# A change to a kernel

A Trainium2 kernel in raw Bass. Each change is traced through the code before it is run; then its result is given, and at the end why.

## The inputs

From the reference program:

~~~python
D_MODEL = 1024
BATCH = 1
SEQ = 512
DEPTH = 1
DEC_BATCH = 8
DEC_SEQ = 1
PAST_LEN = 256
PAGE_SIZE = 128
SSD_EXPAND = 2
D_INNER = SSD_EXPAND * D_MODEL
SSD_HEAD_DIM = 64
SSD_HEADS = D_INNER // SSD_HEAD_DIM
SSD_GROUPS = 4
SSD_HPG = SSD_HEADS // SSD_GROUPS
SSD_STATE = 128
SSD_CONV = 4
SSD_CONV_DIM = D_INNER + 2 * SSD_GROUPS * SSD_STATE
SSD_CHUNK = 128
NSA_HEADS = 16
NSA_KV_HEADS = 4
NSA_GQ = NSA_HEADS // NSA_KV_HEADS
NSA_HEAD_DIM = 64
CMP_LEN = 32
CMP_STRIDE = 16
CMP_RATIO = CMP_LEN // CMP_STRIDE
CMP_HIDDEN = 2 * NSA_HEAD_DIM
SEL_BLOCK = 64
SEL_TOPN = 16
SEL_FORCE = 1.0e4
WINDOW = 512
QUERY_BLOCK = 128
MEM_TOKENS = 256
MEM_HEADS = 4
MEM_HEAD_DIM = 256
D_FF = 2816
FFN_CONV = 3
ROPE_THETA = 10000.0
EPS = 1e-6
N_BRANCH = 3
IN_SIZES = (D_INNER, SSD_CONV_DIM, SSD_HEADS, NSA_HEADS * NSA_HEAD_DIM,
            6 * NSA_KV_HEADS * NSA_HEAD_DIM, 3 * NSA_HEADS, MEM_HEADS * MEM_HEAD_DIM,
            N_BRANCH * D_MODEL)
D_IN_PROJ = sum(IN_SIZES)
~~~

The reference program's inputs, by name, type and shape:

~~~text
x_prompt: float32 [1, 512, 1024]
x_sample: float32 [8, 1, 1024]
cache_nsa_cmp_k: float32 [1, 20, 128, 4, 64]
cache_nsa_cmp_v: float32 [1, 20, 128, 4, 64]
cache_nsa_sel_k: float32 [1, 20, 128, 4, 64]
cache_nsa_sel_v: float32 [1, 20, 128, 4, 64]
state_nsa_win_k: float32 [1, 8, 256, 4, 64]
state_nsa_win_v: float32 [1, 8, 256, 4, 64]
state_ssd_conv: float32 [1, 8, 3, 3072]
state_ssd: float32 [1, 8, 32, 64, 128]
cache_mem_k: float32 [1, 8, 256, 4, 256]
cache_mem_v: float32 [1, 8, 256, 4, 256]
state_ffn_conv: float32 [1, 8, 2, 5632]
page_table: int32 [8, 2]
mem_prompt: float32 [1, 256, 1024]
norm_mix: float32 [1, 1024]
w_in: float32 [1, 1024, 11856]
b_merge: float32 [1, 3, 1024]
ssd_conv_w: float32 [1, 4, 3072]
ssd_conv_b: float32 [1, 3072]
ssd_dt_bias: float32 [1, 32]
ssd_a_log: float32 [1, 32]
ssd_d: float32 [1, 32]
ssd_norm: float32 [1, 2048]
w_ssd_o: float32 [1, 2048, 1024]
nsa_q_norm: float32 [1, 64]
nsa_k_norm: float32 [1, 3, 64]
cmp_k_pe: float32 [1, 32, 64]
cmp_k_w1: float32 [1, 2048, 128]
cmp_k_w2: float32 [1, 128, 64]
cmp_v_pe: float32 [1, 32, 64]
cmp_v_w1: float32 [1, 2048, 128]
cmp_v_w2: float32 [1, 128, 64]
w_nsa_o: float32 [1, 1024, 1024]
mem_norm: float32 [1, 1024]
w_mem_kv: float32 [1, 1024, 2048]
mem_q_norm: float32 [1, 256]
mem_k_norm: float32 [1, 256]
w_mem_o: float32 [1, 1024, 1024]
w_out: float32 [1, 1024, 1024]
norm_ffn: float32 [1, 1024]
w_up: float32 [1, 1024, 5632]
ffn_conv_w: float32 [1, 3, 5632]
ffn_conv_b: float32 [1, 5632]
w_down: float32 [1, 2816, 1024]
~~~

## The kernel

This version passes the check below. Parts that the changes do not touch are left out, as marked.

~~~python
from contextlib import ExitStack
import numpy as np
import concourse.bass as bass
from concourse import mybir
F32 = mybir.dt.float32
F32R = mybir.dt.float32r
I32 = mybir.dt.int32
ACT = mybir.ActivationFunctionType
ALU = mybir.AluOpType
AX_X = mybir.AxisListType.X
P = 128
D_MODEL = 1024
SEQ = 512
DEC = 8
COLS = SEQ + DEC
PAST = 256
PAGE = 128
PAGES = PAST // PAGE
KC = D_MODEL // P
TT = SEQ // P
D_INNER = 2048
DI = D_INNER // P
SSD_HEADS = 32
# ... lines 24 to 29 left out
HEADS = 16
KV = 4
GQ = HEADS // KV
HD = 64
CMP_LEN = 32
CMP_STRIDE = 16
NCP = SEQ // CMP_STRIDE - 1
NCS = PAST // CMP_STRIDE - 1
# ... lines 38 to 45 left out
ROWS = DEC * HEADS
DIAG = P + HEADS
PROMPT = slice(0, SEQ)
SAMPLE = slice(SEQ, COLS)
class Order:
    def __init__(self, eng, sem):
        self.eng, self.sem, self.base, self.n = eng, sem, 0, 0
# ... lines 53 to 55 left out
    def settle(self):
        self.eng.wait_ge(self.sem, self.base + self.n)
    def enter(self, i, per, first=0):
# ... lines 59 to 63 left out
class Stage:
    taken = []
    def __init__(self, nc, ctx):
        self.nc, self.ctx = nc, ctx
    def sb(self, name, shape, dt=F32):
        return self.ctx.enter_context(self.nc.sbuf_tensor(name, shape, dt))
    def ps(self, name, shape):
        return self.ctx.enter_context(self.nc.psum_tensor(name, shape, F32))
    def sem(self, name):
        sem = self.nc.alloc_semaphore(name)
        Stage.taken.append(sem)
        return sem
    @staticmethod
    def retire_semaphores(nc):
        nc.clear_and_free_semaphores(Stage.taken)
        Stage.taken.clear()
        nc.all_engine_barrier()
# ... lines 81 to 89 left out
    def __init__(self, s, name, w_dram, raw=None, rings_of=None):
        self.w, self.kin, self.tiles = w_dram, w_dram.shape[2], w_dram.shape[0]
# ... lines 92 to 98 left out
        self.landed = [s.sem(f"{name}_landed{u}") for u in range(2)]
        self.high, self.low, self.used = s.sem(name + "_high"), s.sem(name + "_low"), s.sem(name + "_used")
        self.begun = False
    def begin(self, block, rings_from=None):
        @block.sync
        def _(sp):
            if rings_from is not None:
                sp.wait_ge(rings_from.low, rings_from.total)
            for b in range(2):
                self.load_piece(sp, 0, b)
        @block.gpsimd
        def _(pool):
            for b in range(2):
                self.write_low_of(pool, 0, b)
# ... lines 113 to 118 left out
    def load_piece(self, sp, i, b):
        t, j = b // self.per, b % self.per
        n = self.chunks(j)
        src = self.w[bass.ds(i * 2 + t, 1), :, j * KC:j * KC + n].rearrange("a p k m -> (a p) k m")
        sp.dma_start(self.raw[:, b % 2, 0:n], src).then_inc(self.landed[b % 2], 16)
    def chunks(self, j):
        return min(KC, self.kin - j * KC)
    def load(self, sp):
        for b in range(2 if self.begun else 0, 2 * self.per):
            if b >= 2:
                sp.wait_ge(self.low, b - 1)
            self.load_piece(sp, 0, b)
        with sp.Fori(1, self.tiles // 2) as i:
            for b in range(2 * self.per):
                sp.wait_ge(self.low, i * (2 * self.per) + (b - 1))
                self.load_piece(sp, i, b)
# ... lines 135 to 159 left out
    def multiply(self, pe, i, b, out, x, chunk, parts, start=True, stop=True):
# ... lines 161 to 189 left out
        block = ctx.enter_context(nc.Block())
        names = [n for n in c if n in d]
        @block.sync
        def _(sp):
            for n in range(2):
                half = slice(n * KC // 2, (n + 1) * KC // 2)
                sp.dma_start(x[:, half, :], d["x"][:, half, :]).then_inc(loaded, 16)
            for n in names:
                sp.dma_start(c[n][:], d[n]).then_inc(loaded, 16)
            sp.wait_ge(loaded, 16 * (2 + len(names)))
# ... lines 200 to 206 left out
        squared, summed, scaled = s.sem(name + "_squared"), s.sem(name + "_summed"), s.sem(name + "_scaled")
        act_order, normed, high, low = (s.sem(name + x) for x in ("_act", "_normed_k", "_high", "_low"))
        landed = s.sem(name + "_landed")
        block = ctx.enter_context(nc.Block())
# ... lines 211 to 213 left out
            def _(sp):
                for n in range(4):
                    sp.dma_start(src[:, n * QUARTER:(n + 1) * QUARTER, :],
                                 src_dram[:, n * QUARTER:(n + 1) * QUARTER, :]).then_inc(landed, 16)
# ... lines 218 to 238 left out
        def _(pe):
            for k in range(chunks):
                pe.wait_ge(squared, k + 1)
                for n, part in enumerate(parts):
                    w = part.stop - part.start
                    mm = pe.matmul(total[:, n, 0:w], ones[:, :], sq[:, k % 2, part], start=k == 0,
                                   stop=k == chunks - 1)
                mm.then_inc(summed, 1)
# ... lines 247 to 276 left out
        dve_order, stored, silu_done = s.sem("ssd_dve"), s.sem("ssd_stored"), s.sem("ssd_silu_done")
        block = ctx.enter_context(nc.Block())
        @block.sync
        def _(sp):
            steps.load(sp)
            sp.dma_start(conv_s[:], d["ssd_state_conv"]).then_inc(state_landed, 16)
            w.load(sp)
            sp.wait_ge(silu_done, XBC)
            sp.dma_start(d["out_p_conv"], tails[:]).then_inc(stored, 16)
            sp.dma_start(d["out_s_conv"], conv_s[:]).then_inc(stored, 16)
            sp.wait_ge(stored, 32)
        @block.gpsimd
        def _(pool):
            w.write_low(pool)
# ... lines 291 to 379 left out
        self.both = s.sb("dt_both", [H, 2, DEC])
# ... lines 381 to 388 left out
        self.dve_order, self.act_order, self.pe_order, self.ready, self.exped, self.expand_landed = (
            s.sem("dt_" + n) for n in ("dve", "act", "pe", "ready", "exped", "expand_landed"))
        self.expand = scratch
    def load(self, sp):
        sp.dma_start(self.expand, self.d["expand"]).then_inc(self.expand_landed, 16)
    def dve_all(self, dve):
        H = SSD_HEADS
        c, dt_raw, dxs, both, dtar, dts, dta = self.c, self.dt_raw, self.dxs, self.both, self.dtar, self.dts, self.dta
# ... lines 397 to 399 left out
        act_order, pe_order, ready, exped = self.act_order, self.pe_order, self.ready, self.exped
# ... lines 401 to 455 left out
        for n, src in enumerate((self.dts, self.dta)):
# ... lines 457 to 462 left out
        rows = self.dtar[:, :, 0, :]
# ... lines 464 to 475 left out
def scan(nc, d, c, xbct, zt, dxs, dtr, ec, wend, cdec, negcum, cumt, scratch):
    W = HPG * HEAD_P
    XC = W // P
    HC = DI // 2
# ... lines 480 to 515 left out
        turned, gained, gated, dve_order, made_r = (s.sem("sc_" + x) for x in (
            "turned", "gained", "gated", "dve", "made_r"))
        diag_ready, on_rows, outer, stepped, read_out = (s.sem("sc_" + x) for x in (
            "diag_ready", "on_rows", "outer", "stepped", "read_out"))
        landed, stored = [s.sem(f"sc_landed{u}") for u in range(TT)], [s.sem(f"sc_stored{u}") for u in range(TT)]
        sample_x, prompt_stored = s.sem("sc_sample_x"), s.sem("sc_prompt_stored")
        block = ctx.enter_context(nc.Block())
# ... lines 523 to 531 left out
            def copy(g, k):
                pos = slice(k * P, (k + 1) * P)
                pool.tensor_copy(bc[:, k % 2, 0, :], at(xbct, g + DI)[:, pos])
                pool.tensor_copy(bc[:, k % 2, 1, :], at(xbct, g + (DI + GROUPS))[:, pos])
                pool.tensor_copy(xs[:, k % 2], xbct[:, bass.ds(g * XC, XC), pos]).then_inc(copied, 1)
# ... lines 537 to 544 left out
                    ins = pool.tensor_tensor(diag[:, k % 2, n], c["ident"][:].unsqueeze(1).broadcast_to([P, G2, P]),
                                             xbct[:, first:first + G2, col].broadcast_to([P, G2, P]), ALU.mult)
# ... lines 547 to 769 left out
def gain_and_square(nc, c, zt, split, r, following):
    with ExitStack() as ctx:
# ... lines 772 to 774 left out
        squared, summed, act_order, gained, high, low = (s.sem("gn_" + x) for x in (
            "squared", "summed", "act", "gained", "high", "low"))
        block = ctx.enter_context(nc.Block())
# ... lines 778 to 796 left out
        def _(pe):
            for k in range(DI):
                pe.wait_ge(squared, k + 1)
                for m, part in enumerate(HALF_PARTS):
                    mm = pe.matmul(total[:, m, 0:HALF], c["ones"][:], sq[:, k % 2, part], start=k == 0,
                                   stop=k == DI - 1)
                mm.then_inc(summed, 1)
        @block.vector
        def _(dve):
            def split_chunk(k):
                dve.wait_ge(high, k + 1)
                dve.tensor_tensor(split[:, 1, k, :], zt[:, k, :], split[:, 0, k, :].bitcast(F32),
                                  ALU.subtract).then_inc(low, 1)
# ... lines 810 to 818 left out
def merge_branch(nc, d, c, name, n, w, src, kin, h, mixed, r, following=None):
    with ExitStack() as ctx:
# ... lines 821 to 824 left out
        pg = s.ps(name + "_pg", [P, 2, 2, 512])
        po = s.ps(name + "_po", [P, 2, 2, 512])
        gated, evacuated, dve_order, high, low = (s.sem(name + x) for x in (
            "_gated", "_evacuated", "_dve", "_src_high", "_src_low"))
        block = ctx.enter_context(nc.Block())
        @block.sync
        def _(sp):
            w.load(sp)
        @block.gpsimd
        def _(pool):
            w.write_low(pool)
        @block.tensor
        def _(pe):
            with pe.Fori(0, KC // 2) as i:
                for u in range(2):
# ... lines 840 to 842 left out
                    if whole:
                        pe.wait_ge(low, kin)
# ... lines 845 to 848 left out
        def _(act):
            act.preload_act_table(ACT.Sigmoid)
            bias = c["b_merge"][:, n * KC:(n + 1) * KC]
# ... lines 852 to 854 left out
            def turn(i, last):
                for u in range(2):
# ... lines 857 to 860 left out
                    act.activation(halves(gate[:, u, :]), pg[:, u, :, 0:HALF], ACT.Sigmoid,
                                   bias=bias[:, bass.ds(t, 1)]).then_inc(gated, 1)
# ... lines 863 to 884 left out
        if following is not None:
            following.begin(block)
NQ = HEADS // 2
NR = NQ + KV
CK, CV, SV = NR, NR + 2, NR + 4
# ... lines 890 to 896 stand in the diff
        sq = s.sb("nq_sq", [P, COLS])
        r = s.sb("nq_r", [P, COLS])
        n = s.sb("nq_n", [P, 2, COLS])
        t2 = s.sb("nq_t2", [P, COLS])
# ... lines 901 to 903 left out
        evacuated, stored, squared, summed, logged, scaled, normed, turned = (s.sem("nq_" + x) for x in (
# ... lines 905 to 907 left out
        block = ctx.enter_context(nc.Block())
        def turns(eng, turn):
            turn(0, (1,), (), False)
            with eng.Fori(1, NR // 2) as i:
                turn(i, (0, 1), (0, 1), False)
            turn(NR // 2, (0,), (0, 1), False)
            with eng.Fori(NR // 2 + 1, w.tiles // 2 - 1) as i:
                turn(i, (), (), False)
# ... lines 916 to 922 stand in the diff
            sp.dma_start(d["out_cmp"], qk[:, CK:CK + 4, :]).then_inc(stored, 16)
            sp.dma_start(d["out_v"], vt[:]).then_inc(stored, 16)
            sp.wait_ge(stored, 48)
        @block.gpsimd
        def _(pool):
            w.write_low(pool)
        @block.tensor
        def _(pe):
            def turn(i, norm, rotate, last):
                for u in range(2):
# ... lines 933 to 935 left out
                    if u in norm:
# ... lines 937 to 939 left out
                        mm.then_inc(summed, 1)
                    if u in rotate:
# ... lines 942 to 944 left out
                        mm.then_inc(turned, 1)
            turns(pe, turn)
        @block.scalar
        def _(act):
            act.preload_act_table_set("natural_log_exp_and_others")
            w.write_first(act)
            for name, table in tables.items():
                act.dma_start(table[:], d[name]).then_inc(tables_landed, 16)
            def turn(i, norm, rotate, last):
                for u in range(2):
                    t = i * 2 + u
                    if u in norm:
                        act.wait_ge(evacuated, t + 2)
                        act.activation(sq[:], at(qk, t - 1), ACT.Square).then_inc(squared, 1)
                    w.write_ahead(act, i, u, last)
                    if u in norm:
                        act.wait_ge(summed, t)
                        if rotate:
                            act.wait_ge(normed, t - 1)
                        act.activation(halves(r[:]), pss[:, :, 0:HALF], ACT.Ln, scale=1.0 / HD,
                                       bias=c["eps"][:, 0:1]).then_inc(logged, 1)
                        act.wait_ge(logged, t)
                        act.activation(r[:], r[:], ACT.Exp, scale=-0.5).then_inc(scaled, 1)
            turns(act, turn)
        @block.vector
        def _(dve):
            dve.memset(t2[:], 0.0).then_inc(evacuated, 2)
            dve.wait_ge(tables_landed, 16 * len(tables))
# ... lines 973 to 979 left out
            def rotate_tile(t, u):
                dve.wait_ge(normed, t + 1)
                dve.tensor_tensor(at(qk, t), n[:, u, :], c["cos"][:], ALU.mult).then_inc(times_cos, 1)
                dve.wait_ge(turned, t + 1)
                dve.tensor_tensor(halves(t2[:]), prt[:, :, 0:HALF], halves(c["sin"][:]), ALU.mult).then_inc(times_sin, 1)
                dve.wait_ge(times_sin, t + 1)
                dve.tensor_tensor(at(qk, t), at(qk, t), t2[:], ALU.add).then_inc(rotated, 1)
# ... lines 987 to 995 left out
            with dve.Fori(1, NR // 2) as i:
                turn(i, (0, 1), (0, 1), False)
            turn(NR // 2, (0,), (0, 1), False)
            for dst, first, stop in ((qk, NR // 2 + 1, SV // 2), (vt, SV // 2, w.tiles // 2)):
# ... lines 1000 to 1197 stand in the diff
    GROUPS_T = [[2, 3], [1], [0]]
    EV = 1 + 2 * len(GROUPS_T)
    PARTS = 1 + TT
    with ExitStack() as ctx:
        s = Stage(nc, ctx)
        qs = s.sb("ap_qs", [P, 2, SEQ])
# ... lines 1204 to 1214 left out
        copied, scored, shifted, exped = (s.sem("ap_" + x) for x in ("copied", "scored", "shifted", "exped"))
        scaled, scaled_w, turned, evacuated = (s.sem("ap_" + x) for x in ("scaled", "scaled_w", "turned", "evac"))
        summed, written, dve_order, pool_ready, windows = (s.sem("ap_" + x) for x in (
            "summed", "written", "dve", "pool_ready", "windows"))
        table = s.sb("ap_table", [1, DEC * PAGES], I32)
        table_landed, pages_landed = s.sem("ap_table_landed"), s.sem("ap_pages_landed")
        block = ctx.enter_context(nc.Block())
# ... lines 1222 to 1229 left out
        def _(sp):
            sp.dma_start(table[:], d["page_table"]).then_inc(table_landed, 16)
            sp.wait_ge(table_landed, 16)
            for q in range(DEC):
                for g in range(PAGES):
                    page = sp.value_load(table[0:1, q * PAGES + g:q * PAGES + g + 1], min_val=0,
                                         max_val=d["pool_sel_k"].shape[0] - 1)
                    sp.dma_start(kt_sel[:, :, q, g * PAGE:(g + 1) * PAGE],
                                 d["pool_sel_k"][bass.ds(page, 1)].rearrange("a p k n -> (a p) k n")
                                 ).then_inc(pages_landed, 16)
# ... lines 1240 to 1242 left out
            sp.wait_ge(pages_landed, 16 * DEC * PAGES)
        @block.gpsimd
        def _(pool):
            def copy(g, ch):
                pool.tensor_copy(qs[:, ch, :], at(qk, g + ch * GQ)[:, PROMPT]).then_inc(copied, 1)
            def scale(g, u):
# ... lines 1249 to 1267 left out
        def _(pe):
            ident = c["ident"]
            def score(g, u, part, first=False):
                v = g * UNITS + u
                ch, half = u // 2, slice((u % 2) * HD, (u % 2 + 1) * HD)
                if part == 0:
                    if u % 2 == 0:
                        pe.wait_ge(copied, g * 2 + (ch + 1))
                    if not first:
                        pe.wait_ge(shifted, v * 5 - 4)
# ... lines 1278 to 1438 left out
        vt = s.sb("as_vt", [P, DEC, PAGES, KV * HD])
# ... lines 1440 to 1447 left out
        table = s.sb("as_table", [1, DEC * PAGES], I32)
# ... lines 1449 to 1456 left out
        table_landed, k_landed = s.sem("as_table_landed"), s.sem("as_k_landed")
        v_landed, vw_landed = s.sem("as_v_landed"), s.sem("as_vw_landed")
        pe_order, act_order, dve_order, pool_order = (s.sem("as_" + x) for x in ("pe", "act", "dve", "pool"))
        dve_steps, shift_ready = s.sem("as_dve_steps"), s.sem("as_shift_ready")
        PE_SEL_VALUES = 6
        block = ctx.enter_context(nc.Block())
# ... lines 1463 to 1476 left out
        def _(pool):
            pool.memset(qd[:], 0.0).then_inc(pool_order, 1)
            pool.memset(pd[:], 0.0).then_inc(pool_order, 1)
# ... lines 1480 to 1600 left out
MD = D_MODEL // MEM_HEADS
HALVES = MD // P
# ... lines 1603 to 1610 left out
        evacuated, stored = s.sem("mp_evacuated"), s.sem("mp_stored")
        block = ctx.enter_context(nc.Block())
        @block.sync
        def _(sp):
            w.load(sp)
            sp.wait_ge(evacuated, 2 + 2 * MC)
            sp.dma_start(d["out_mem_v"], mkv[:, MC:2 * MC, :]).then_inc(stored, 16)
            sp.wait_ge(stored, 16)
        @block.tensor
        def _(pe):
            for first, stop, x, parts in ((0, MC, mem, (slice(0, MEM),)), (MC, turns, h, HALF_PARTS)):
                with pe.Fori(first, stop) as i:
                    for u in range(2):
                        pe.wait_ge(evacuated, i * 2 + (u + 1))
                        w.multiply(pe, i, u, lambda n: pp[:, u, n, 0:parts[n].stop - parts[n].start], x, 0, parts)
        @block.scalar
        def _(act):
            w.write_first(act)
            def turn(i, last):
                for u in range(2):
                    w.write_ahead(act, i, u, last)
            tile_loop(act, 0, turns, turn)
# ... lines 1633 to 1655 left out
        pv = s.ps("mn_pv", [P, 2, 512])
        squared, summed, logged, scaled, normed = (s.sem("mn_" + x) for x in (
            "squared", "summed", "logged", "scaled", "normed"))
        stored, rows_done, rows_out = s.sem("mn_stored"), s.sem("mn_rows"), s.sem("mn_rows_out")
        block = ctx.enter_context(nc.Block())
# ... lines 1661 to 1712 left out
        def _(sp):
            sp.wait_ge(normed, MEM_HEADS)
            sp.dma_start(d["out_mem_k"], mk).then_inc(stored, 16)
            sp.wait_ge(stored, 16)
# ... lines 1717 to 1726 left out
        scored, shifted, exped, weighted, turned, evacuated, summed, written, dve_order = (s.sem("am_" + x) for x in (
            "scored", "shifted", "exped", "weighted", "turned", "evacuated", "summed", "written", "dve"))
        block = ctx.enter_context(nc.Block())
# ... lines 1730 to 1814 left out
        landed = [s.sem(f"sm_landed{u}") for u in range(slots)]
        used, pe_order, act_order, dve_order, zeroed = (s.sem("sm_" + x) for x in ("used", "pe", "act", "dve", "zeroed"))
        dve_steps, shift_ready = s.sem("sm_dve_steps"), s.sem("sm_shift_ready")
        block = ctx.enter_context(nc.Block())
        @block.gpsimd
        def _(pool):
            pool.memset(qd[:], 0.0).then_inc(zeroed, 1)
            pool.memset(wd[:], 0.0).then_inc(zeroed, 1)
        @block.sync
        def _(sp):
            for u in range(slots):
                sp.dma_start(ring[:, u], d["mem_kv"][u]).then_inc(landed[u], 16)
            with sp.Fori(0, 2 * DEC // slots - 1) as i:
                for u in range(slots):
                    sp.wait_ge(used, i * slots + (u + 1))
                    sp.dma_start(ring[:, u], d["mem_kv"][bass.ds(i * slots + (u + slots), 1)].rearrange(
                        "a p k n -> (a p) k n")).then_inc(landed[u], 16)
# ... lines 1832 to 1906 left out
        evacuated, stored, high, low, loaded = (s.sem(name + v) for v in (
            "_evacuated", "_stored", "_src_high", "_src_low", "_loaded"))
        block = ctx.enter_context(nc.Block())
        @block.sync
        def _(sp):
            if whole:
                sp.wait_ge(low, kin)
                sp.dma_start(dst[:], again).then_inc(loaded, 16)
            w.load(sp)
            if out is not None:
                sp.wait_ge(evacuated, 2 + KC)
                sp.dma_start(out, dst[:]).then_inc(stored, 16)
                sp.wait_ge(stored, 16)
        @block.gpsimd
        def _(pool):
            w.write_low(pool)
# ... lines 1923 to 1933 left out
        def _(act):
            w.write_first(act)
            if whole:
                high_of(act, src, x, kin, high)
            def turn(i, last):
                for u in range(2):
                    w.write_ahead(act, i, u, last)
            tile_loop(act, 0, KC // 2, turn)
# ... lines 1942 to 1954 left out
def expand_ffn(nc, d, c, h, act_t, w, following):
    with ExitStack() as ctx:
# ... lines 1957 to 1964 left out
        evacuated, convolved, silued, dve_order, state_landed, stored, made, high, low = (s.sem("up_" + x) for x in (
            "evacuated", "convolved", "silued", "dve", "state_landed", "stored", "made", "out_high", "out_low"))
        PER_HALF = 1 + 1 + (FCONV - 1) + 1 + 1 + 1
        TILE = 2 * PER_HALF - 1
        block = ctx.enter_context(nc.Block())
        @block.sync
        def _(sp):
            sp.dma_start(conv_s[:], d["ffn_state"]).then_inc(state_landed, 16)
            w.load(sp)
        @block.gpsimd
        def _(pool):
            w.write_low(pool)
        @block.tensor
        def _(pe):
            with pe.Fori(0, FC // 2) as i:
                for u in range(2):
                    pe.wait_ge(evacuated, i * 2 + (u + 1))
                    for m in range(2):
                        w.multiply(pe, i, 2 * u + m, lambda n: pp[:, u, m, n, 0:HALF], h, 0, HALF_PARTS)
# ... lines 1984 to 1988 left out
            def join(t, u):
                act.wait_ge(convolved, t + 3)
                act.activation(sil[:, u, :], acc[:, u, 0, :], ACT.Silu).then_inc(silued, 1)
                act.wait_ge(made, t + 1)
                act.copy(act_t[:, 0, bass.ds(t, 1), :].rearrange("p a n -> p (a n)"), sil[:, u, :]).then_inc(high, 1)
# ... lines 1994 to 2062 left out
        def _(sp):
            sp.wait_ge(low, FC)
            sp.dma_start(d["out_p_ffn"], tails[:]).then_inc(stored, 16)
            sp.dma_start(d["out_s_ffn"], conv_s[:]).then_inc(stored, 16)
            sp.wait_ge(stored, 32)
# ... lines 2068 to 2075 left out
NSA_CONSTANTS = {
# ... lines 2077 to 2087 left out
def build_layer(nc, d):
    both = (PROMPT, SAMPLE)
    Stage.taken.clear()
    with ExitStack() as whole:
# ... lines 2092 to 2094 left out
        mixed, gates_raw = top.sb("mixed", [P, KC, COLS]), top.sb("gates_raw", [3 * HEADS, COLS])
# ... lines 2096 to 2121 left out
        with ExitStack() as ctx:
            s = Stage(nc, ctx)
            ot = s.sb("ot", [P, KC, COLS])
            with ExitStack() as inner:
                s = Stage(nc, inner)
                nsa = {n: s.sb("c_" + n, shape) for n, shape in NSA_CONSTANTS.items()}
                qk = s.sb("qk", [P, SV, COLS])
                vr = s.sb("vr", [P, TT + 1, 2 * KV * HD])
                gates, gates_s = s.sb("gates", [P, TT, 3 * HEADS]), s.sb("gates_s", [ROWS, 3])
                kct, vcp, vcs = s.sb("kct", [P, CMP_P + CMP_S]), s.sb("vcp", [P, KV, HD]), s.sb("vcs", [P, KV, HD])
# ... lines 2132 to 2139 stand in the diff
            Stage.retire_semaphores(nc)
            w = SplitWeights(Stage(nc, ctx), "mn", d["w_nsa_merge"])
            merge_branch(nc, d, c, "mn", 1, w, ot, KC, h, mixed, None)
        with ExitStack() as late:
            w_out = SplitWeights(Stage(nc, late), "po", d["w_out"])
# ... lines 2145 to 2172 left out
def tiles(w):
# ... lines 2174 to 2177 left out
def constants():
    f = np.float32
    i = np.arange(P)
    pos = np.concatenate([np.arange(SEQ), np.full(DEC, PAST)]).astype(f)
# ... lines 2182 to 2185 left out
    rotate = np.zeros((P, P), f)
# ... lines 2187 to 2195 left out
    return {
        "ident": np.eye(P, dtype=f), "ident2": np.tile(np.eye(SSD_HEADS, dtype=f), (2, 1)), "ones": np.ones((P, P), f),
# ... lines 2198 to 2208 left out
        "eps": np.full((P, 1), EPS, f),
    }
def by_pair(pool):
    lead = pool.shape[:-3]
    n = len(lead)
# ... lines 2214 to 2219 stand in the diff
    cut = np.cumsum([D_INNER, XBC * P, SSD_HEADS, HEADS * HD, 6 * KV * HD, 3 * HEADS, D_MODEL])
    wz, wxbc, wdt, wq, wkv, wg, wqm, wm = np.split(f["w_in"], cut, axis=1)
    order = [2 * GQ * ch + GQ * par + g for ch in range(2) for g in range(GQ) for par in range(2)]
    wq = wq.reshape(D_MODEL, HEADS, HD)[:, order].reshape(D_MODEL, HEADS * HD)
    w_nsa_o = f["w_nsa_o"].reshape(HEADS, HD, D_MODEL)[order].reshape(HEADS * HD, D_MODEL)
    ck, cv, sk, sv, wk, wv = np.split(wkv, 6, axis=1)
    first = np.zeros((D_MODEL, 2 * P), np.float32)
# ... lines 2227 to 2239 left out
    a = {
# ... lines 2241 to 2244 left out
        "w_qk": tiles(np.concatenate([wq, sk, wk, ck, cv, sv, wv], axis=1)),
        "w_nsa_merge": np.concatenate([tiles(merge[1]), tiles(w_nsa_o)], axis=2),
        "w_mkv_qm": tiles(np.concatenate([f["w_mem_kv"], wqm], axis=1)),
        "w_mem_merge": np.concatenate([tiles(merge[2]), tiles(f["w_mem_o"])], axis=2),
        "w_out": tiles(f["w_out"]),
# ... lines 2250 to 2256 stand in the diff
        "win_v": win_v.reshape(DEC, PAGES, P, KV * HD).transpose(2, 0, 1, 3),
        "win_k_rows": win_k.reshape(DEC, -1), "win_v_rows": win_v.reshape(DEC, -1),
        "cmp_w1": np.stack([f[n].reshape(CMP_LEN // 2, P, P).transpose(1, 0, 2) for n in ("cmp_k_w1", "cmp_v_w1")], 1),
        "cmp_w2": np.stack([np.tile(f[n], (1, 2)) for n in ("cmp_k_w2", "cmp_v_w2")], 1),
        "cmp_pe": np.stack([p.reshape(CMP_LEN // 2, P).T for p in pe], 1),
# ... lines 2262 to 2304 left out
    for n, shape in OUTPUTS.items():
        d[n] = nc.dram_tensor(n, shape, F32, kind="ExternalOutput").ap()
    d["gates_turn"] = nc.dram_tensor("gates_turn", [DEC, 3 * HEADS], F32, kind="Internal").ap()
# ... lines 2308 to 2316 left out
~~~

## The check

Each version is built for the chip and then run in the instruction-level simulator with its race detector on. The run must end, and the outputs must be finite and agree with the reference within bounds. A version can fail by a data race, a semaphore race, a deadlock, NaN or inf, wrong values, a read of memory that it has not written, or a refusal by the build. The simulator fills memory that was never written with NaN and refuses most reads of bytes that still belong to an earlier tile.

## Change 1, to the kernel above

~~~diff
--- before.py
+++ after.py
@@ -890,7 +890,24 @@
 CMP_P = KV * NCP
 CMP_S = KV * DEC * NCS
 QK_SCALE = HD ** -0.5
-def project_nsa(nc, d, c, h, qk, vt, tables):
+class CompressedPages:
+    def __init__(self, s, d):
+        self.d = d
+        self.rows = s.sb("cp_rows", [P, 2, DEC * PAGES, KV, CMP_STRIDE // 2, PAGE // CMP_STRIDE])
+        self.table = s.sb("cp_table", [1, DEC * PAGES], I32)
+        self.table_landed = s.sem("cp_table_landed")
+        self.landed = [s.sem("cp_landed_" + x) for x in "kv"]
+    def load_table(self, sp):
+        sp.dma_start(self.table[:], self.d["page_table"]).then_inc(self.table_landed, 16)
+    def load(self, sp, n):
+        if n == 0:
+            sp.wait_ge(self.table_landed, 16)
+        pools = [self.d["pool_cmp_" + x] for x in "kv"]
+        page = sp.value_load(self.table[0:1, n:n + 1], min_val=0, max_val=pools[0].shape[0] - 1)
+        for kind, pool in enumerate(pools):
+            sp.dma_start(self.rows[:, kind, n], pool[bass.ds(page, 1)].rearrange("a p k l n -> (a p) k l n")
+                         ).then_inc(self.landed[kind], 16)
+def project_nsa(nc, d, c, h, qk, vt, tables, pages):
     with ExitStack() as ctx:
         s = Stage(nc, ctx)
         w = SplitWeights(s, "nq", d["w_qk"])
@@ -916,7 +933,14 @@
             turn(w.tiles // 2 - 1, (), (), True)
         @block.sync
         def _(sp):
-            w.load(sp)
+            pages.load_table(sp)
+            for b in range(2):
+                w.load_piece(sp, 0, b)
+            for t in range(2, w.tiles):
+                sp.wait_ge(w.low, t - 1)
+                w.load_piece(sp, t // 2, t % 2)
+                if t - 2 < DEC * PAGES:
+                    pages.load(sp, t - 2)
             sp.wait_ge(rotated, NR)
             sp.dma_start(d["out_k"], qk[:, NQ:NR, :]).then_inc(stored, 16)
             sp.wait_ge(evacuated, 2 + w.tiles)
@@ -1000,198 +1024,187 @@
                 with dve.Fori(first, stop) as i:
                     for u in range(2):
                         evacuate(i, u, dst, (i - (first if dst is vt else 0)) * 2 + u)
-def turn_rows(d, c, s, block, vt, gates_raw, vr, gates, gates_s):
+def compress_rows(nc, d, c, qk, kct, vcp, vcs, vt, gates_raw, vr, gates, gates_s, pages, scratch):
+    LANES = CMP_STRIDE // 2
+    STEP = KV * (SEQ // CMP_STRIDE) + 2
+    ROW = LANES * STEP + SEQ // CMP_STRIDE
+    CHUNKS = PAST // CMP_STRIDE
     G = 3 * HEADS
-    gs = s.sb("tr_gs", [DEC, G])
-    pv = s.ps("tr_pv", [P, 2, 512])
-    pg = s.ps("tr_pg", [P, TT + 1, G])
-    rows_done, rows_out, gates_done, gates_out, stored = (s.sem("tr_" + x) for x in (
-        "rows_done", "rows_out", "gates_done", "gates_out", "stored"))
-    parts = [(slice(i * P, (i + 1) * P), P) for i in range(TT)] + [(SAMPLE, DEC)]
-    @block.tensor
-    def _(pe):
-        for i, (part, m) in enumerate(parts):
-            mm = pe.transpose(pg[0:m, i, :], gates_raw[:, part], c["ident"][0:G, 0:G])
-        mm.then_inc(gates_done, 1)
-        for i, (part, m) in enumerate(parts):
-            if i >= 2:
-                pe.wait_ge(rows_out, i)
-            for k in range(4):
-                mm = pe.transpose(pv[0:m, i % 2, k * P:(k + 1) * P], vt[:, k, part], c["ident"][:])
-            mm.then_inc(rows_done, 1)
-    @block.scalar
-    def _(act):
-        act.preload_act_table(ACT.Sigmoid)
-        act.wait_ge(gates_done, 1)
-        act.activation(gs[:], pg[0:DEC, TT, :], ACT.Sigmoid).then_inc(gates_out, 1)
-        act.activation(gates[:], pg[:, 0:TT, :], ACT.Sigmoid)
-        act.wait_ge(gates_out, 1)
-        act.dma_start(d["gates_turn"], gs[:]).then_inc(stored, 16)
-        act.wait_ge(stored, 16)
-        act.dma_start(gates_s[:], d["gates_turn"].rearrange("s (h b) -> (s h) b", b=3)).then_inc(stored, 16)
-    @block.vector
-    def _(dve):
-        dve.memset(vr[:, TT, :], 0.0).then_inc(rows_out, 1)
-        dve.wait_ge(rows_out, 1)
-        for i, (part, m) in enumerate(parts):
-            dve.wait_ge(rows_done, i + 1)
-            dve.tensor_copy(vr[0:m, i, :], pv[0:m, i % 2, :]).then_inc(rows_out, 1)
-    return stored
-def compress_rows(nc, d, c, qk, kct, vcp, vcs, vt, gates_raw, vr, gates, gates_s):
-    PAIRS = CMP_LEN // 2
+    PW = CMP_P + NCP
     NP_ALL = CMP_P + CMP_S
     with ExitStack() as ctx:
         s = Stage(nc, ctx)
-        tp = s.sb("cm_tp", [P, KV, SEQ])
-        ts = s.sb("cm_ts", [P, 2, KV, DEC // 2, PAST])
-        w1 = s.sb("cm_w1", [P, 2, PAIRS, P])
+        flat = scratch[:].rearrange("p a b -> p (a b)")[:, 0:2 * ROW].rearrange("p (k n) -> p k n", k=2)
+        w1 = s.sb("cm_w1", [P, 2, 2 * LANES, P])
         w2 = s.sb("cm_w2", [P, 2, 2 * HD])
-        pos = s.sb("cm_pos", [P, 2, PAIRS])
+        pos = s.sb("cm_pos", [P, 2, 2 * LANES])
         pb = s.sb("cm_pb", [P, 2])
-        hid = s.sb("cm_hid", [P, NP_ALL])
+        hid = [s.sb("cm_hid" + x, [P, NP_ALL]) for x in "kv"]
         r = s.sb("cm_r", [P, NP_ALL])
         n = s.sb("cm_n", [P, NP_ALL])
         t2 = s.sb("cm_t2", [P, NP_ALL])
-        table = s.sb("cm_table", [1, DEC * PAGES], I32)
-        php = s.ps("cm_php", [P, 512])
-        phs = s.ps("cm_phs", [P, 512])
-        ppe = php[:, 510:512]
+        gs = s.sb("tr_gs", [DEC, G])
+        firsts = [x[:, 0:KV * DEC * CHUNKS].rearrange("p (k s n) -> p k s n", k=KV, s=DEC) for x in (n, t2)]
+        php0 = s.ps("cm_php", [P, 512])
+        pha = s.ps("cm_pha", [P, 2, 512])
+        phb = s.ps("cm_phb", [P, 2, 512])
         pa = s.ps("cm_pa", [P, 2, 512])
         pv = s.ps("cm_pv", [P, 2, KV, HD])
-        w_landed, table_landed, half_used = s.sem("cm_w_landed"), s.sem("cm_table"), s.sem("cm_half_used")
-        pages_landed = [s.sem(f"cm_pages{u}") for u in range(2)]
+        php = [x[:, 0:PW] for x in (php0, pv[:].rearrange("p a k n -> p (a k n)"))]
+        pg = pv[:].rearrange("p a k n -> p (a k n)")[:, 0:(TT + 1) * G].rearrange("p (i g) -> p i g", g=G)
+        w_landed, w2_landed, laid = [s.sem(f"cm_w_landed{u}") for u in range(2)], s.sem("cm_w2_landed"), s.sem("cm_laid")
+        turned = [s.sem(f"cm_turned{u}") for u in range(2)]
+        summed, moved, joined, hidden = (s.sem("cm_" + x) for x in ("summed", "moved", "joined", "hidden"))
         products, act_order, dve_order = s.sem("cm_products"), s.sem("cm_act"), s.sem("cm_dve")
-        turned = [s.sem(f"cm_turned{u}") for u in range(2)]
-        shifted = s.sem("cm_shifted")
+        rows_done, rows_out, gates_done, gates_out, gates_laid = (s.sem("tr_" + x) for x in (
+            "rows_done", "rows_out", "gates_done", "gates_out", "stored"))
         block = ctx.enter_context(nc.Block())
         parts = ((0, CMP_P), (CMP_P, NP_ALL))
+        rows = [(slice(i * P, (i + 1) * P), P) for i in range(TT)] + [(SAMPLE, DEC)]
+        def lanes(kind):
+            return flat[:, kind, 0:LANES * STEP].rearrange("p (l x) -> p l x", l=LANES)
+        def lay_rows(eng, kind, par):
+            for kv in range(KV):
+                src = qk[(kv % 2) * HD:(kv % 2 + 1) * HD, CK + 2 * kind + kv // 2, PROMPT].rearrange(
+                    "p (n l two) -> p l n two", l=LANES, two=2)[:, :, :, par]
+                ins = eng.tensor_copy(lanes(kind)[par * HD:(par + 1) * HD, :, kv * 32:(kv + 1) * 32], src)
+            ins.then_inc(turned[par], 1)
         @block.sync
         def _(sp):
-            sp.dma_start(table[:], d["page_table"]).then_inc(table_landed, 16)
-            sp.dma_start(w1[:], d["cmp_w1"]).then_inc(w_landed, 16)
-            sp.dma_start(w2[:], d["cmp_w2"]).then_inc(w_landed, 16)
-            sp.dma_start(pos[:], d["cmp_pe"]).then_inc(w_landed, 16)
-            sp.wait_ge(table_landed, 16)
-            for kind, name in enumerate(("pool_cmp_k", "pool_cmp_v")):
-                for q in range(DEC):
-                    part, qq = q // (DEC // 2), q % (DEC // 2)
-                    if kind and qq == 0:
-                        sp.wait_ge(half_used, part + 1)
-                    for g in range(PAGES):
-                        page = sp.value_load(table[0:1, q * PAGES + g:q * PAGES + g + 1], min_val=0,
-                                             max_val=d[name].shape[0] - 1)
-                        src = d[name][bass.ds(page, 1)].rearrange("a p k n -> (a p) k n")
-                        lo = g * PAGE
-                        sp.dma_start(ts[0:HD, part, :, qq, lo:lo + PAGE], src).then_inc(pages_landed[part], 16)
-                        skip = 1 if g == 0 else 0
-                        sp.dma_start(ts[HD:P, part, :, qq, lo - 1 + skip:lo - 1 + PAGE],
-                                     src[:, :, skip:PAGE]).then_inc(pages_landed[part], 16)
-        def turn_rows_under(eng, kind, half):
-            for kv in range(KV):
-                rows = slice((kv % 2) * HD, (kv % 2 + 1) * HD)
-                last = eng.tensor_copy(tp[half * HD:(half + 1) * HD, kv, 0:SEQ - half],
-                                       qk[rows, CK + 2 * kind + kv // 2, half:SEQ])
-            last.then_inc(turned[half], 1)
-        gates_laid = turn_rows(d, c, s, block, vt, gates_raw, vr, gates, gates_s)
+            sp.dma_start(pos[:], d["cmp_pe"]).then_inc(laid, 16)
+            for kind in range(2):
+                sp.dma_start(w1[:, kind], d["cmp_w1"][:, kind]).then_inc(w_landed[kind], 16)
+            sp.dma_start(w2[:], d["cmp_w2"]).then_inc(w2_landed, 16)
+            sp.wait_ge(gates_laid, 32)
         @block.gpsimd
         def _(pool):
+            pool.memset(flat[:, :, LANES * STEP:], 0.0).then_inc(turned[0], 1)
             for kind in range(2):
-                if kind:
-                    pool.wait_ge(half_used, 1)
-                turn_rows_under(pool, kind, 0)
+                lay_rows(pool, kind, 0)
         @block.tensor
         def _(pe):
-            pe.wait_ge(w_landed, 48)
+            for i, (part, m) in enumerate(rows):
+                mm = pe.transpose(pg[0:m, i, :], gates_raw[:, part], c["ident"][0:G, 0:G])
+            mm.then_inc(gates_done, 1)
+            for i, (part, m) in enumerate(rows):
+                if i >= 2:
+                    pe.wait_ge(rows_out, i)
+                for k in range(4):
+                    mm = pe.transpose(pa[0:m, i % 2, k * P:(k + 1) * P], vt[:, k, part], c["ident"][:])
+                mm.then_inc(rows_done, 1)
             for kind in range(2):
-                pe.wait_ge(turned[0], kind + 1)
-                pe.wait_ge(turned[1], kind + 1)
-                for l in range(PAIRS):
-                    pe.matmul(php[:, 0:CMP_P], w1[:, kind, l, :],
-                              tp[:, :, 2 * l:2 * l + CMP_STRIDE * (NCP - 1) + 1:CMP_STRIDE],
-                              start=l == 0, stop=l == PAIRS - 1)
-                for part in range(2):
-                    pe.wait_ge(pages_landed[part], 16 * DEC * PAGES * (kind + 1))
-                    out = phs[:, 0:CMP_S].rearrange("p (k s) -> p k s", k=KV)[
-                        :, :, part * (DEC // 2) * NCS:(part + 1) * (DEC // 2) * NCS]
-                    for l in range(PAIRS):
-                        mm = pe.matmul(out, w1[:, kind, l, :],
-                                       ts[:, part, :, :, 2 * l:2 * l + CMP_STRIDE * (NCS - 1) + 1:CMP_STRIDE].rearrange(
-                                           "p k s n -> p (k s) n"),
-                                       start=l == 0, stop=l == PAIRS - 1)
-                    mm.then_inc(half_used, 1)
-                for l in range(PAIRS):
-                    mm = pe.matmul(ppe[:, kind:kind + 1], w1[:, kind, l, :], pos[:, kind, l:l + 1], start=l == 0,
-                                   stop=l == PAIRS - 1)
-                mm.then_inc(products, 1)
-                pe.wait_ge(act_order, 3 * (kind + 1) if kind == 0 else 3 + 3 + 3)
-                if kind == 0:
-                    for m, (a, b) in enumerate(parts):
-                        mm = pe.matmul(pa[:, m, 0:b - a], w2[:, 0, :], hid[:, a:b], start=True, stop=True)
-                    mm.then_inc(products, 1)
-                    pe.wait_ge(act_order, 4)
-                    pe.wait_ge(dve_order, 1)
-                    for m, (a, b) in enumerate(parts):
-                        mm = pe.matmul(pa[:, m, 0:b - a], c["head_ones"][:], r[:, a:b], start=True, stop=True)
-                    mm.then_inc(products, 1)
-                    pe.wait_ge(dve_order, 2)
-                    for m, (a, b) in enumerate(parts):
-                        mm = pe.matmul(pa[:, m, 0:b - a], c["rotate"][:], n[:, a:b], start=True, stop=True)
-                    mm.then_inc(products, 1)
-                else:
-                    for kv in range(KV):
-                        pe.matmul(pv[0:NCP, 0, kv, :], hid[:, kv * NCP:(kv + 1) * NCP], w2[:, 1, 0:HD], start=True,
-                                  stop=True)
-                    for kv in range(KV):
-                        a = CMP_P + kv * DEC * NCS
-                        mm = pe.matmul(pv[0:DEC * NCS, 1, kv, :], hid[:, a:a + DEC * NCS], w2[:, 1, 0:HD],
-                                       start=True, stop=True)
-                    mm.then_inc(products, 1)
+                pe.wait_ge(w_landed[kind], 16)
+                if kind:
+                    pe.wait_ge(gates_out, 2)
+                pe.wait_ge(turned[0], kind + 2)
+                pe.wait_ge(turned[1], kind + 2)
+                for l in range(LANES):
+                    for half in range(2):
+                        x = flat[:, kind, l * STEP + half:l * STEP + half + (KV + 1) * 32].rearrange(
+                            "p (a n) -> p a n", a=KV + 1)[:, :, 0:NCP]
+                        pe.matmul(php[kind], w1[:, kind, half * LANES + l, :], x, start=l + half == 0,
+                                  stop=l + half == LANES)
+                pe.wait_ge(pages.landed[kind], 16 * DEC * PAGES)
+                for half, out in enumerate((pha, phb)):
+                    for l in range(LANES):
+                        mm = pe.matmul(out[:, kind, :], w1[:, kind, half * LANES + l, :], pages.rows[:, kind, :, :, l, :],
+                                       start=l == 0, stop=l == LANES - 1)
+                    mm.then_inc(summed, 1)
+            pe.wait_ge(w2_landed, 16)
+            pe.wait_ge(hidden, 2)
+            pe.wait_ge(rows_out, 1 + len(rows))
+            for m, (a, b) in enumerate(parts):
+                mm = pe.matmul(pa[:, m, 0:b - a], w2[:, 0, :], hid[0][:, a:b], start=True, stop=True)
+            mm.then_inc(products, 1)
+            pe.wait_ge(hidden, 4)
+            for kv in range(KV):
+                pe.matmul(pv[0:NCP, 0, kv, :], hid[1][:, kv * NCP:(kv + 1) * NCP], w2[:, 1, 0:HD], start=True, stop=True)
+            for kv in range(KV):
+                a = CMP_P + kv * DEC * NCS
+                mm = pe.matmul(pv[0:DEC * NCS, 1, kv, :], hid[1][:, a:a + DEC * NCS], w2[:, 1, 0:HD], start=True,
+                               stop=True)
+            mm.then_inc(products, 1)
+            pe.wait_ge(act_order, 1)
+            pe.wait_ge(dve_order, 1)
+            for m, (a, b) in enumerate(parts):
+                mm = pe.matmul(pa[:, m, 0:b - a], c["head_ones"][:], r[:, a:b], start=True, stop=True)
+            mm.then_inc(products, 1)
+            pe.wait_ge(dve_order, 2)
+            for m, (a, b) in enumerate(parts):
+                mm = pe.matmul(pa[:, m, 0:b - a], c["rotate"][:], n[:, a:b], start=True, stop=True)
+            mm.then_inc(products, 1)
         @block.scalar
         def _(act):
-            o = Order(act, act_order)
+            act.preload_act_table(ACT.Sigmoid)
+            act.wait_ge(gates_done, 1)
+            act.activation(gs[:], pg[0:DEC, TT, :], ACT.Sigmoid).then_inc(gates_out, 1)
+            act.activation(gates[:], pg[:, 0:TT, :], ACT.Sigmoid).then_inc(gates_out, 1)
+            act.wait_ge(gates_out, 1)
+            act.dma_start(d["gates_turn"], gs[:]).then_inc(gates_laid, 16)
+            act.wait_ge(gates_laid, 16)
+            act.dma_start(gates_s[:], d["gates_turn"].rearrange("s (h b) -> (s h) b", b=3)).then_inc(gates_laid, 16)
             act.preload_act_table(ACT.Silu)
             for kind in range(2):
-                act.wait_ge(products, 1 if kind == 0 else 5)
-                o(act.activation(pb[:, kind:kind + 1], ppe[:, kind:kind + 1], ACT.Copy))
-                o.settle()
-                o(act.activation(hid[:, 0:CMP_P], php[:, 0:CMP_P], ACT.Silu, bias=pb[:, kind:kind + 1]))
-                o(act.activation(hid[:, CMP_P:], phs[:, 0:CMP_S], ACT.Silu, bias=pb[:, kind:kind + 1]))
-                if kind == 0:
-                    act.wait_ge(products, 2)
-                    act.activation(r[:, 0:CMP_P], pa[:, 0, 0:CMP_P], ACT.Square)
-                    o(act.activation(r[:, CMP_P:], pa[:, 1, 0:CMP_S], ACT.Square))
-                    act.wait_ge(products, 3)
-                    act.activation(r[:, 0:CMP_P], pa[:, 0, 0:CMP_P], ACT.Ln, scale=1.0 / HD, bias=c["eps"][:, 0:1])
-                    o(act.activation(r[:, CMP_P:], pa[:, 1, 0:CMP_S], ACT.Ln, scale=1.0 / HD, bias=c["eps"][:, 0:1]))
-                    o.settle()
-                    o(act.activation(r[:], r[:], ACT.Exp, scale=-0.5))
+                act.wait_ge(summed, 2 * kind + 1)
+                out = firsts[kind].rearrange("p k s (g n) -> p (s g) k n", g=PAGES)
+                act.activation(pb[:, kind:kind + 1], php[kind][:, CMP_P:CMP_P + 1], ACT.Copy)
+                act.copy(out, pha[:, kind, :].rearrange("p (x k n) -> p x k n", x=DEC * PAGES, k=KV)).then_inc(moved, 1)
+                act.wait_ge(moved, kind + 1)
+                act.activation(hid[kind][:, 0:CMP_P], php[kind][:, 0:CMP_P], ACT.Silu,
+                               bias=pb[:, kind:kind + 1]).then_inc(hidden, 1)
+                act.wait_ge(joined, kind + 1)
+                act.activation(hid[kind][:, CMP_P:].rearrange("p (k s n) -> p k s n", k=KV, s=DEC),
+                               firsts[kind][:, :, :, 0:NCS], ACT.Silu, bias=pb[:, kind:kind + 1]).then_inc(hidden, 1)
+            act.wait_ge(dve_order, 1)
+            act.activation(r[:], n[:], ACT.Square).then_inc(act_order, 1)
+            act.wait_ge(products, 3)
+            act.activation(r[:, 0:CMP_P], pa[:, 0, 0:CMP_P], ACT.Ln, scale=1.0 / HD, bias=c["eps"][:, 0:1])
+            act.activation(r[:, CMP_P:], pa[:, 1, 0:CMP_S], ACT.Ln, scale=1.0 / HD,
+                           bias=c["eps"][:, 0:1]).then_inc(act_order, 1)
+            act.wait_ge(act_order, 2)
+            act.activation(r[:], r[:], ACT.Exp, scale=-0.5).then_inc(act_order, 1)
         @block.vector
         def _(dve):
-            o = Order(dve, dve_order)
             gain = c["cmp_gain"][:, 0:1]
-            turn_rows_under(dve, 0, 1)
-            dve.wait_ge(half_used, 1)
-            turn_rows_under(dve, 1, 1)
+            dve.memset(vr[:, TT, :], 0.0).then_inc(rows_out, 1)
+            lay_rows(dve, 0, 1)
+            dve.wait_ge(laid, 16)
+            for kind in range(2):
+                ins = dve.tensor_copy(lanes(kind)[:, :, KV * 32:KV * 32 + 2],
+                                      pos[:, kind, :].rearrange("p (a l) -> p l a", a=2))
+            ins.then_inc(turned[1], 1)
+            dve.wait_ge(rows_out, 1)
+            for i, (part, m) in enumerate(rows):
+                dve.wait_ge(rows_done, i + 1)
+                dve.tensor_copy(vr[0:m, i, :], pa[0:m, i % 2, :]).then_inc(rows_out, 1)
+            lay_rows(dve, 1, 1)
+            def join(kind):
+                dve.wait_ge(moved, kind + 1)
+                dve.wait_ge(summed, 2 * kind + 2)
+                second = phb[:, kind, :].rearrange("p (s g k n) -> p s g k n", s=DEC, g=PAGES, k=KV)
+                first = firsts[kind].rearrange("p k s n -> p s k n")
+                half = CHUNKS // PAGES
+                dve.tensor_tensor(first[:, :, :, 0:half - 1], first[:, :, :, 0:half - 1], second[:, :, 0, :, 1:half], ALU.add)
+                dve.tensor_tensor(first[:, :, :, half - 1:CHUNKS - 1], first[:, :, :, half - 1:CHUNKS - 1],
+                                  second[:, :, 1], ALU.add).then_inc(joined, 1)
+            join(0)
+            join(1)
+            dve.wait_ge(products, 1)
+            dve.tensor_copy(n[:, 0:CMP_P], pa[:, 0, 0:CMP_P])
+            dve.tensor_copy(n[:, CMP_P:], pa[:, 1, 0:CMP_S]).then_inc(dve_order, 1)
             dve.wait_ge(products, 2)
-            dve.wait_ge(act_order, 4)
-            dve.tensor_copy(n[:, 0:CMP_P], pa[:, 0, 0:CMP_P])
-            o(dve.tensor_copy(n[:, CMP_P:], pa[:, 1, 0:CMP_S]))
-            dve.wait_ge(act_order, 6)
-            dve.wait_ge(dve_order, 1)
-            o(dve.scalar_tensor_tensor(out=n[:], in0=n[:], scalar=gain, in1=r[:], op0=ALU.mult, op1=ALU.mult))
-            o.settle()
-            dve.wait_ge(products, 4)
-            o(dve.tensor_tensor(t2[:, 0:CMP_P], pa[:, 0, 0:CMP_P], c["cmp_sin"][:, 0:CMP_P], ALU.mult))
-            o(dve.tensor_tensor(t2[:, CMP_P:], pa[:, 1, 0:CMP_S], c["cmp_sin"][:, CMP_P:], ALU.mult))
-            o(dve.tensor_tensor(n[:], n[:], c["cmp_cos"][:], ALU.mult))
-            o.settle()
-            dve.tensor_tensor(kct[:], n[:], t2[:], ALU.add)
-            dve.wait_ge(products, 6)
             dve.tensor_copy(vcp[0:NCP], pv[0:NCP, 0])
             dve.tensor_copy(vcs[0:DEC * NCS], pv[0:DEC * NCS, 1])
-        @block.sync
-        def _(sp):
-            sp.wait_ge(gates_laid, 32)
+            dve.wait_ge(act_order, 3)
+            dve.wait_ge(dve_order, 1)
+            dve.scalar_tensor_tensor(out=n[:], in0=n[:], scalar=gain, in1=r[:], op0=ALU.mult,
+                                     op1=ALU.mult).then_inc(dve_order, 1)
+            dve.wait_ge(products, 4)
+            dve.tensor_tensor(t2[:, 0:CMP_P], pa[:, 0, 0:CMP_P], c["cmp_sin"][:, 0:CMP_P], ALU.mult)
+            dve.tensor_tensor(t2[:, CMP_P:], pa[:, 1, 0:CMP_S], c["cmp_sin"][:, CMP_P:], ALU.mult)
+            dve.tensor_tensor(n[:], n[:], c["cmp_cos"][:], ALU.mult).then_inc(dve_order, 1)
+            dve.wait_ge(dve_order, 3)
+            dve.tensor_tensor(kct[:], n[:], t2[:], ALU.add)
 def attend_prompt(nc, d, c, qk, vr, gates, kct, vcp, ot, kt_sel):
     UNITS = KV
     BLOCKS = [(kb, i) for kb in range(TT) for i in range(kb, TT)]
@@ -2132,8 +2145,9 @@
                 c.update(nsa)
                 with ExitStack() as rows:
                     vt = Stage(nc, rows).sb("vt", [P, 4, COLS])
-                    project_nsa(nc, d, c, h, qk, vt, nsa)
-                    compress_rows(nc, d, c, qk, kct, vcp, vcs, vt, gates_raw, vr, gates, gates_s)
+                    pages = CompressedPages(Stage(nc, rows), d)
+                    project_nsa(nc, d, c, h, qk, vt, nsa, pages)
+                    compress_rows(nc, d, c, qk, kct, vcp, vcs, vt, gates_raw, vr, gates, gates_s, pages, ot)
                 kt_sel = Stage(nc, inner).sb("kt_sel", [P, 2, DEC, PAST + 1])
                 attend_prompt(nc, d, c, qk, vr, gates, kct, vcp, ot, kt_sel)
                 attend_sample_nsa(nc, d, c, qk, vr, gates_s, kct, vcs, ot, kt_sel)
@@ -2214,6 +2228,9 @@
     a = pool.reshape(lead + (pool.shape[-3], KV // 2, 2, HD))
     a = a.transpose(tuple(range(n)) + (n + 2, n + 3, n + 1, n))
     return a.reshape(lead + (P, KV // 2, pool.shape[-3]))
+def by_lane(pool):
+    a = pool.reshape(-1, PAGE // CMP_STRIDE, CMP_STRIDE // 2, 2, KV, HD).transpose(0, 3, 5, 4, 2, 1)
+    return a.reshape(-1, P, KV, CMP_STRIDE // 2, PAGE // CMP_STRIDE)
 def lay_out(v):
     f = {n: np.asarray(a)[0] if np.asarray(a).ndim and n not in (
         "x_prompt", "x_sample", "page_table", "mem_prompt") else np.asarray(a) for n, a in v.items()}
@@ -2250,7 +2267,7 @@
         "w_up": np.concatenate([tiles(f["w_up"][:, :D_FF]), tiles(f["w_up"][:, D_FF:])], axis=2),
         "w_down": tiles(f["w_down"]),
         "ssd_state": state, "ssd_state_conv": conv, "ffn_state": ffn.reshape(P, FC, 2, DEC * FCONV),
-        "pool_cmp_k": f["cache_nsa_cmp_k"].transpose(0, 3, 2, 1), "pool_cmp_v": f["cache_nsa_cmp_v"].transpose(0, 3, 2, 1),
+        "pool_cmp_k": by_lane(f["cache_nsa_cmp_k"]), "pool_cmp_v": by_lane(f["cache_nsa_cmp_v"]),
         "pool_sel_k": by_pair(f["cache_nsa_sel_k"]),
         "pool_sel_v": f["cache_nsa_sel_v"].reshape(-1, PAGE, KV * HD),
         "win_k": by_pair(win_k).transpose(1, 2, 0, 3),
~~~

### Trace

1. Hunks in order.
- `CompressedPages`: SBUF `cp_rows` [P,2,16,4,8,8], `cp_table`, three semaphores. `project_nsa` takes `pages`.
- `project_nsa` sync: `w.load(sp)` is unrolled over tiles, with page loads between.
- `turn_rows` is folded into `compress_rows`, whose windows become eight lanes in `flat`, a view of `ot`. PSUM tiles are `php0`, `pha`, `phb`, `pa`, `pv`, with `pg` and `php[1]` as views of `pv`. `firsts` are views of `n` and `t2`.
- `build_layer` passes `pages` and `ot`. `by_lane` lays out the compressed pools.

2. Weight loads. `w_qk` has 1024 + 6*256 = 2560 columns, so 20 tiles, and `per` is 1 for kin = 8. The old loop waited `low >= i*2 + (b-1)`: 1 at i=1, b=0, and 18 at i=9, b=1. The new one waits `t - 1`: t=2 gives 1, t=10 gives 9, t=19 gives 18. Piece (t//2, t%2) names the same tile and ring slot. `w` is created inside this function, so nothing was begun earlier. The counts agree.

3. Page loads. n = t-2 runs over 0..17, guarded to 0..15, so all 16 pages are loaded. The table wait at n=0 precedes every `value_load` on the same queue. Each `landed[kind]` gets 16 DMAs, total 256. Can an intermediate count mislead? The only wait is `16 * DEC * PAGES` = 256, the full total, which matches the Trainium skill on DMA completion (only the full count means landed). The DMAs may outlive the project block, but `pages` lives in `rows` and covers both calls, and its semaphores are retired only later.

4. Layout. `by_lane` reshapes tokens to (n=8, l=8, two), then transposes to page, two, HD, KV, l, n. Partition is two*64+hd, which is also how `cmp_w1` pair rows are arranged. `rows[:, kind, n]` is [P,4,8,8], equal to the source after its rearrange. It closes.

5. Prompt lanes. STEP = 130, ROW = 1040+32 = 1072, and two rows are 2144 of `ot`'s 4160 elements. `lay_rows` source is [64,8,32] with token n*16+2l+par; the destination is [64,8,32]. The matmul view starts at l*130+half, covers 5*32 and takes 31 of each 32. For kv=3, half=1, n=30 it reads column 127, chunk 31: the correct second half. For a=4, n=0 it reads 128+half, where DVE put `pos` pair half*8+l. For n>0 it reads the next lane.

6. Is any such byte unwritten? At l=7, half=1 the last element is 910+1+128+30 = 1069, and the slice ends at 1071, below 1072. Columns 1040..1071 come from the Pool `memset`, for both kinds. `turned[0]`: memset 1, kind 0 makes 2, kind 1 makes 3. `turned[1]`: lay 1, pos copies (both kinds) 2, lay of kind 1 makes 3. PE waits `kind + 2` on both, so 2 and 3. Every byte is covered, and writes for kind 1 do not touch the row PE reads for kind 0.

7. Accumulation. `start=l + half == 0` is true only at (0,0); `stop` only at l=7, half=1. Output is 155 columns, x is 5*31 = 155. The bias is column CMP_P = 124, which is a=4, n=0. `pha[:, kind, :]` takes 512 = 16*4*8. Groups sit in separate banks and none is interleaved with another, so `first_mm` clears only its own.

8. PSUM space: 1+2+2+2+1 = 8 banks, exactly the eight available. Bank sharing: `pg` uses 240 columns of `pv`. ACT reads it twice, each raising `gates_out`; PE writes `php[1]` only after `gates_out >= 2`. Then PE writes `pv` again after `hidden >= 4`, which follows the `pb` copy and the hid read of `php[1]`. DVE reads `pv` after `products >= 2`, after which PE writes only `pa`. No pair is left open.

9. Bank `pa`: row transpose i=2 waits `rows_out >= 2` (memset 1, copy 0), i=4 waits 4 (copy 2 done). The first product waits 6 = 1+5. Head_ones waits `dve_order 1` (both `pa` reads done) and `act_order 1`. Rotate waits `dve_order 2`, which DVE raises after `act_order 3`, so both Ln reads are over. `pha` bank kind is read at `summed >= 2*kind+1`, while PE has moved on to `phb`; DVE reads `phb` at `2*kind+2`. Those are clear as well.

10. Aliased `n` and `t2`. `firsts` needs 4*8*16 = 512 of 604 columns. DVE overwrites `n` at `products >= 1`, which PE raises after `hidden >= 2`, that is after ACT read `firsts[0]`. `t2` is overwritten at `products >= 4`, after PE's `hidden >= 4`. Correct order in both cases.

11. Join arithmetic. Window w needs first[w] + second[w+1]. For 0..6: second of page 0, chunks 1..7. For 7..14: page 1, chunks 0..7. Shapes are [P,8,4,7] and [P,8,4,8], three free dimensions, one PSUM input each. ACT's `out` merges s (step 16) and g (step 8) into 16 steps of 8, a legal single dimension. `hid` tail is 4*8*15 = 480.

12. Same-engine reads after writes. `pb` is used as bias after `moved >= kind + 1`, raised by the copy behind it on in-order ACT. r: Ln inc 2, waited before Exp, inc 3. DVE waits `dve_order 1` before the gain, `products 4` (after `dve_order 2`) before cos, and `dve_order 3` before the add; both `t2` writes precede that increment on a strict FIFO. In-place n after PE's rotate read is ordered by `products 4`.

13. Could it stall? PE's transposes need only DVE's memset and row copies. DVE reaches the row copies after `laid`. PE kind 0 needs `turned` 2 and pages; kind 1 needs DVE's lay, which sits before `join(0)`. ACT's `joined 1` needs `moved 1`, which ACT raised earlier. `hidden` 2 and 4 follow. There is no cycle. `gates_laid` is 32, waited by SP.

14. Scratch `ot`: no printed line uses it before `attend_prompt`, in a later block. The w1, w2 and pos loads each have their own semaphore, waited before use.

15. Space and resources. Compress before held about 68 KB (`ts` 32 KB, `tp` 8 KB, w1 16 KB); now about 62 KB with the pages. `project_nsa` gains 32.8 KB over its rings and about 10 KB of tiles. Ring sizes are left out, so the total cannot be formed; a rough estimate is near the old compress peak. Semaphores grow by about five; the running total is also not printed.

16. Weighing. No fault was found in order, layout or counts. The riskiest new access is the aliasing of `pv` by `pg`, `php[1]` and the value products, closed by `pe.wait_ge(gates_out, 2)` and `pe.wait_ge(hidden, 4)`. What remains is unseen SBUF space in `project_nsa`. The forecast is that the version will pass.

Verdict before the run: it passes the check (chance of passing: 82 in 100).

### Result

The version passed the check. It also gave the right result on a Trainium2 chip.

## Why change 1 passed

A near version failed with a data race:

~~~text
PsumBankConflict: PSUM bank conflict (core 0): Activation READ(cm_php) and the earlier PE WRITE(cm_php) both use PSUM bank 0, partitions 0-31, and nothing orders them: the earlier instruction is PE instruction #4805 and engine Activation is only synchronized with PE instructions through #4795.
Prior Instruction I-5625 :  PE Matmult out=[dt.float32@cm_php_set+256:[[512, 128], [1, 155]]] in=[dt.float32@ot_set+1073:[[4160, 128], [32, 5], [1, 31]], dt.float32@cm_w1_set+3072:[[4096, 128], [1, 128]]] start_tensor_calc=False stop_tensor_calc=False tile_size=(128, 128) tile_position=(0, 0) 
[cut]
~~~

From that version to this one:

~~~diff
--- before.py
+++ after.py
@@ -1046,9 +1046,10 @@
         gs = s.sb("tr_gs", [DEC, G])
         firsts = [x[:, 0:KV * DEC * CHUNKS].rearrange("p (k s n) -> p k s n", k=KV, s=DEC) for x in (n, t2)]
-        php = s.ps("cm_php", [P, 2, 256])
+        php0 = s.ps("cm_php", [P, 512])
         pha = s.ps("cm_pha", [P, 2, 512])
         phb = s.ps("cm_phb", [P, 2, 512])
         pa = s.ps("cm_pa", [P, 2, 512])
         pv = s.ps("cm_pv", [P, 2, KV, HD])
+        php = [x[:, 0:PW] for x in (php0, pv[:].rearrange("p a k n -> p (a k n)"))]
         pg = pv[:].rearrange("p a k n -> p (a k n)")[:, 0:(TT + 1) * G].rearrange("p (i g) -> p i g", g=G)
         w_landed, w2_landed, laid = [s.sem(f"cm_w_landed{u}") for u in range(2)], s.sem("cm_w2_landed"), s.sem("cm_laid")
@@ -1094,4 +1095,6 @@
             for kind in range(2):
                 pe.wait_ge(w_landed[kind], 16)
+                if kind:
+                    pe.wait_ge(gates_out, 2)
                 pe.wait_ge(turned[0], kind + 2)
                 pe.wait_ge(turned[1], kind + 2)
@@ -1100,5 +1103,5 @@
                         x = flat[:, kind, l * STEP + half:l * STEP + half + (KV + 1) * 32].rearrange(
                             "p (a n) -> p a n", a=KV + 1)[:, :, 0:NCP]
-                        pe.matmul(php[:, kind, 0:PW], w1[:, kind, half * LANES + l, :], x, start=l + half == 0,
+                        pe.matmul(php[kind], w1[:, kind, half * LANES + l, :], x, start=l + half == 0,
                                   stop=l + half == LANES)
                 pe.wait_ge(pages.landed[kind], 16 * DEC * PAGES)
@@ -1115,5 +1118,4 @@
             mm.then_inc(products, 1)
             pe.wait_ge(hidden, 4)
-            pe.wait_ge(gates_out, 2)
             for kv in range(KV):
                 pe.matmul(pv[0:NCP, 0, kv, :], hid[1][:, kv * NCP:(kv + 1) * NCP], w2[:, 1, 0:HD], start=True, stop=True)
@@ -1146,15 +1148,14 @@
                 act.wait_ge(summed, 2 * kind + 1)
                 out = firsts[kind].rearrange("p k s (g n) -> p (s g) k n", g=PAGES)
-                act.activation(pb[:, kind:kind + 1], php[:, kind, CMP_P:CMP_P + 1], ACT.Copy)
+                act.activation(pb[:, kind:kind + 1], php[kind][:, CMP_P:CMP_P + 1], ACT.Copy)
                 act.copy(out, pha[:, kind, :].rearrange("p (x k n) -> p x k n", x=DEC * PAGES, k=KV)).then_inc(moved, 1)
                 act.wait_ge(moved, kind + 1)
-                act.activation(hid[kind][:, 0:CMP_P], php[:, kind, 0:CMP_P], ACT.Silu,
+                act.activation(hid[kind][:, 0:CMP_P], php[kind][:, 0:CMP_P], ACT.Silu,
                                bias=pb[:, kind:kind + 1]).then_inc(hidden, 1)
                 act.wait_ge(joined, kind + 1)
                 act.activation(hid[kind][:, CMP_P:].rearrange("p (k s n) -> p k s n", k=KV, s=DEC),
                                firsts[kind][:, :, :, 0:NCS], ACT.Silu, bias=pb[:, kind:kind + 1]).then_inc(hidden, 1)
-            act.wait_ge(products, 1)
-            act.activation(r[:, 0:CMP_P], pa[:, 0, 0:CMP_P], ACT.Square)
-            act.activation(r[:, CMP_P:], pa[:, 1, 0:CMP_S], ACT.Square).then_inc(act_order, 1)
+            act.wait_ge(dve_order, 1)
+            act.activation(r[:], n[:], ACT.Square).then_inc(act_order, 1)
             act.wait_ge(products, 3)
             act.activation(r[:, 0:CMP_P], pa[:, 0, 0:CMP_P], ACT.Ln, scale=1.0 / HD, bias=c["eps"][:, 0:1])
~~~

The easiest place to break is `php`. ACT reads kind 0's sums (the `pb` copy and the `Silu` into `hid[0]`) once `summed` reaches 1. By then PE may already be in kind 1, which waits on weights, `gates_out` and `turned`, but on nothing that follows those reads. Order therefore does not protect them. The address split does: `php = [x[:, 0:PW] for x in (php0, pv[:]...)]` puts the kinds in two different banks.

The near version had one tensor, `[P, 2, 256]`, which is 2 KiB or one bank. Its message names PE writing `cm_php_set+256` (kind 1) with 155 columns, against an Activation read of `cm_php` in bank 0. The columns are disjoint but the bank is shared. The deciding rule comes from the message, and the Trainium skill's PSUM page agrees: two engines on one bank × quadrant collide even at disjoint columns.

Moving kind 1 into the `pv` bank creates a duty towards `pg`. It is met by `pe.wait_ge(gates_out, 2)`, now placed before the kind 1 matmuls. The later value products into `pv` wait for `hidden >= 4`, after ACT's last read of `php[1]`.

The trace in hindsight. The forecast was right. Step 8 carried most of it: eight banks, and the two waits that guard `pv` against `pg` and `php[1]`. It did not pose the near version's question, ACT reading `php[0]` under PE's kind 1 writes. Only step 7's "separate banks" covers that, and there it was said of accumulation. One sentence of step 5 is false, though harmlessly: for a=4 and half=0, n=1 reads column 129 of the same lane (the second `pos` pair), and only from n=2 on is it the next lane. Those output columns are never read. The counts hold on recount: 155 columns, last element 1069, 604 columns, `rows_out` 6, 256 per page semaphore, five more semaphores. Step 2 took `per` from a left-out line, and step 15 guessed at the ring sizes and left the semaphore total open. The pass settles that both fit.

To carry over. When a kernel drops the wait that kept one engine behind another's PSUM reads, and nothing else orders the two, check that the two turns lie in different banks or quadrants, not merely in different columns of one bank. When a tensor moves into another's bank, move the wait for that bank's earlier readers ahead of its first write.
